# A change to a kernel

A Trainium2 kernel in Tile for eight cores. Each change is traced through the code before it is run; then its result is given, and at the end why.

## The inputs

From the reference program:

~~~python
D_MODEL = 1024
BATCH = 1
SEQ = 256
DEPTH = 2
CTX_LEN = 256
GRID_W = 64
N_DIFF_HEADS = 4
DIFF_HEAD_DIM = 64
DIFF_V_DIM = 2 * DIFF_HEAD_DIM
DIFF_WIDTH = N_DIFF_HEADS * DIFF_V_DIM
ROPE_FREQS = DIFF_HEAD_DIM // 4
ROPE_THETA = 10000.0
Q_BLOCK = 128
POOL_WINDOWS = (2, 4, 8, 16)
N_POOL_GROUPS = len(POOL_WINDOWS)
POOL_GROUP_DIM = D_MODEL // 8
POOL_WIDTH = N_POOL_GROUPS * POOL_GROUP_DIM
MIX_WIDTH = DIFF_WIDTH + POOL_WIDTH
MIX_IN_WIDTH = 3 * DIFF_WIDTH + POOL_WIDTH
CONV_WIDTH = 31
CONV_CH = D_MODEL
D_FF = 2816
N_MOD = 9
N_EVEN = (DEPTH + 1) // 2
N_ODD = DEPTH // 2
ALPHA = (2.0 * DEPTH) ** 0.25
BETA = (8.0 * DEPTH) ** -0.25
FFN_HALF = 0.5
LN_EPS = 1e-5
kernel_name = 'hybrid_diffattn_pool_conformer_dit'
_first_inputs = setup_float32
~~~

The reference program's inputs, by name, type and shape, before any split over the cores:

~~~text
x: bfloat16 [1, 256, 1024]
c: bfloat16 [1, 1024]
ctx: bfloat16 [1, 256, 1024]
c_ctx: bfloat16 [1024]
w_ada: bfloat16 [2, 1024, 9216]
b_ada: bfloat16 [2, 9216]
ln_g: bfloat16 [2, 3, 1024]
ln_b: bfloat16 [2, 3, 1024]
w_ffn_in: bfloat16 [2, 2, 1024, 5632]
w_ffn_out: bfloat16 [2, 2, 2816, 1024]
w_mix_in: bfloat16 [1, 1024, 2048]
w_mix_out: bfloat16 [1, 1024, 1024]
lam_q1: bfloat16 [1, 64]
lam_k1: bfloat16 [1, 64]
lam_q2: bfloat16 [1, 64]
lam_k2: bfloat16 [1, 64]
subln_g: bfloat16 [1, 128]
w_pool: bfloat16 [1, 4, 128, 128]
pool_scale: bfloat16 [1, 512]
w_c1: bfloat16 [1, 1024, 2048]
b_c1: bfloat16 [1, 2048]
w_dw: bfloat16 [1, 31, 1024]
b_dw: bfloat16 [1, 1024]
conv_ln_g: bfloat16 [1, 1024]
conv_ln_b: bfloat16 [1, 1024]
w_c2: bfloat16 [1, 1024, 1024]
b_c2: bfloat16 [1, 1024]
~~~

## The kernel

This version passes the check below. Parts that the changes do not touch are left out, as marked.

~~~python
import math
from contextlib import ExitStack
import ml_dtypes
import numpy as np
import concourse.bass as bass
from concourse import mybir
F32 = mybir.dt.float32
I32 = mybir.dt.int32
BF = mybir.dt.bfloat16
ALU = mybir.AluOpType
AF = mybir.ActivationFunctionType
AX = mybir.AxisListType
G8 = [list(range(8))]
ALPHA = math.sqrt(2.0)
# ... lines 15 to 19 left out
def _rope_tables():
# ... lines 21 to 27 left out
    src = np.where(pair == 0, p + 16, p - 16)
    rot[src, p] = np.where(pair == 0, -1.0, 1.0)
    return np.cos(ang).astype(np.float32), np.sin(ang).astype(np.float32), rot
def _pool_bands():
    out = np.zeros((8, 2, 128, 128), np.float32)
    for r in range(8):
        win, half = (2, 4, 8, 16)[r % 4], r // 4
        for c in range(128):
            pos = half * 128 + c
            lo, hi = max(pos - win // 2, 0), min(pos - win // 2 + win, 256)
# ... lines 38 to 42 left out
def kernel(tc, ins, outs):
# ... lines 44 to 46 left out
    hd = pid % 4
# ... lines 48 to 51 left out
    ET = mybir.EngineType
    with ExitStack() as es:
        sb = es.enter_context(tc.sbuf_pool(name="sb", bufs=1))
        wk = es.enter_context(tc.sbuf_pool(name="wk", bufs=2))
        pm = es.enter_context(tc.psum_pool(name="pm", bufs=3))
        py = es.enter_context(tc.psum_pool(name="py", bufs=2))
        pz = es.enter_context(tc.psum_pool(name="pz", bufs=2))
        pst = es.enter_context(tc.psum_pool(name="pst", bufs=1))
        def T(shape, dt, name):
            return sb.tile(shape, dt, name=name)
        def PS(shape, dt=F32, name="mm"):
            return pm.tile(shape, dt, name=name, tag="mm")
# ... lines 64 to 66 left out
            return ap.unsqueeze(1).to_broadcast([ap.shape[0], k, ap.shape[1]])
        def mrg(ap):
            return ap.rearrange("p k c t -> p k (c t)")
        V, A, PE = nc.vector, nc.scalar, nc.tensor
# ... lines 71 to 78 stand in the diff
        convr = T([128, 8, 2, 16], BF, "convr")
# ... lines 80 to 86 stand in the diff
        def sem():
            nsem[0] += 1
            return cc.sems[nsem[0] - 1]
        def allgather(dst, src, pat):
            s = sem()
            inc = cc.remote_dma_broadcast_einops(dst, src, remote_sem=s, repeat=pat)
            cc.wait_inc(s, inc, acquire=[dst])
        def alltoall(dst, src, pat):
            s = sem()
            inc = cc.remote_dma_broadcast_einops(dst, src, remote_sem=s, rearrange=pat)
# ... lines 97 to 100 left out
        stH = T([32, 128], BF, "stH")
        stA = T([128, 128], BF, "stA")
        stB = T([128, 128], BF, "stB")
        V.memset(stG[:], 0.0)
        V.memset(stH[:], 0.0)
        V.memset(stA[:], 0.0)
        V.memset(stB[:], 0.0)
        A.dma_start(out=mats[:], in_=c_mats[:])
        A.dma_start(out=stC[0:8, :], in_=ins["c"][:, :].rearrange("o (r f) -> (o r) f", f=128))
        A.dma_start(out=stC[8:16, :], in_=ins["c_ctx"][:].rearrange("(r f) -> r f", f=128))
        A.preload_act_table(AF.Silu)
        adA = wk.tile([128, 8, 1152], BF, name="adA", tag="ada", bufs=1)
        ad0, ad1a, ad1b = adA[:, :, 0:256], adA[:, :, 256:640], adA[:, :, 640:1152]
# ... lines 114 to 116 left out
        def ada_src(l, off, n):
            return ada[l].rearrange("(k p) n -> p k n", p=128)[:, :, bass.ds(pid * n + off, n)]
        def dma(out, in_, after=None):
            d = nc.sync.dma_start(out=out, in_=in_)
            if after is not None:
                tc.add_manual_dep(d.ins, after.ins.name,
                                  mybir.DependencyInfo(mybir.DependencyClass.Sync, mybir.DependencyReason.DATA),
                                  reason="release this group of loads")
            return d
# ... lines 126 to 129 left out
        def ba_rows(st, r, l, off, n):
            dma(st[r:r + n, :], ba[l, bass.ds(pid * n * 128 + off, n * 128)].rearrange("(r f) -> r f", f=128))
        ba_rows(stG, 0, 0, 0, 2)
        ba_rows(stG, 2, 0, 2048, 3)
        class Ffn:
            def __init__(self, l, i):
                self.w1 = wk.tile([128, 8, 2, 352], BF, name="w1", tag="w1", bufs=3)
                self.w2 = wk.tile([128, 3, 1024], BF, name="w2", tag="w2", bufs=3)
                self.src = ins["w_ffn_in"][l, i].rearrange("(k p) (g n) -> p k g n", p=128, g=2)[:, :, :, bass.ds(pid * 352, 352)]
                self.so = ins["w_ffn_out"][l, i]
            def load1(self, kk, g, after=None):
                dma(self.w1[:, kk:kk + 4, g, :], self.src[:, kk:kk + 4, g, :], after)
            def load2(self, after=None):
                dma(self.w2[:, 0:2, :], self.so[0:256, :].rearrange("(j p) n -> p j n", p=128), after)
                dma(self.w2[0:96, 2, :], self.so[256:352, :])
            def load(self, after=None):
                for i, (kk, g) in enumerate(((0, 0), (4, 0), (0, 1), (4, 1))):
                    self.load1(kk, g, after if i == 0 else None)
                self.load2()
        W = [Ffn(0, 0)]
# ... lines 150 to 152 left out
        ident = mats[:, 0, :]
# ... lines 154 to 159 left out
        def warm(n):
            ps = pst.tile([128, 512], F32, name="warm", tag="st")
            for _ in range(n):
                PE.matmul(ps[:], lhsT=junk[:, 0:128], rhs=junk[:], start=True, stop=True)
# ... lines 164 to 178 left out
        for dst, src in ((stA[18:66, :], ins["ln_g"][:].rearrange("l i (k f) -> (l i k) f", f=128)),
                         (stA[66:114, :], ins["ln_b"][:].rearrange("l i (k f) -> (l i k) f", f=128)),
                         (stA[114:122, :], ins["b_c2"][0].rearrange("(k f) -> k f", f=128)),
                         (stA[122:123, :], ins["subln_g"][:])):
            A.dma_start(out=dst, in_=src)
        def modvec(adw, ntile, bias, dst):
            ps = PS([128, ntile, 2])
            for t in range(ntile):
                for k in range(8):
                    PE.matmul(ps[:, t, :], lhsT=adw[:, k, t * 128:(t + 1) * 128], rhs=silc[:, :, k],
                              start=(k == 0), stop=(k == 7))
            loc = wk.tile([128, ntile, 2], F32, name="mloc", tag=f"mloc{ntile}", bufs=1)
            r = V.tensor_tensor(out=loc[:], in0=ps[:], in1=bc(bias, 2), op=ALU.add)
            allgather(dst[:].rearrange("p (r t) s -> p r t s", r=8), loc[:], "R p t s -> S p R t s")
            return r
        s0 = T([128, 8, 2], F32, "s0")
        def to_T(src, a, hi=None):
            ps = [pool.tile([128, 4, 128], BF, name="xT", tag=tag) for pool, tag in ((pm, "mm"), hi or (py, "y"))]
# ... lines 197 to 199 left out
        def mod_in(xt, s):
# ... lines 201 to 204 left out
            for k in range(4, 8):
                A.activation(hm[:, k, :], xt[1][:, k - 4, :], AF.Identity, bias=m0[:, k, s:s + 1], scale=s0[:, k, s:s + 1])
            return hm
        def own_resid(xt, name):
            h = T([128, 8, 16], F32, name)
            for i in range(2):
                V.tensor_scalar(out=h[:, 4 * i:4 * i + 4], in0=xt[i][:, :, bass.ds(pidv * 16, 16)], scalar1=ALPHA, scalar2=None, op0=ALU.mult)
            return h
        gt = T([128, 5, 8], F32, "gt")
        def gate(idx, src_ap, mul):
            V.tensor_scalar(out=gt[:, idx, :], in0=src_ap, scalar1=mul, scalar2=None, op0=ALU.mult)
            return gt[:, idx, :]
        class Chunk:
            def __init__(self, rhs, w, recv):
                self.rhs, self.w, self.recv = rhs, w, recv
            def g_mm(self, j, gu):
                m = 96 if j == 2 else 128
                if j == 0 and gu == 0:
                    self.a = wk.tile([128, 3, 128], BF, name="act", tag="act")
                    self.ps = {}
                if gu == 0:
                    self.ps[j] = PS([128, 2, 128])
                for k in range(8):
                    i = PE.matmul(self.ps[j][0:m, gu, :], lhsT=self.w.w1[:, k, gu, j * 128:j * 128 + m], rhs=self.rhs(k), start=(k == 0), stop=(k == 7))
                if (j, gu) == (1, 0):
                    self.mark = i
            def silu(self, j):
                m = 96 if j == 2 else 128
                self.sl = wk.tile([128, 128], F32, name="sl", tag="sl")
                A.activation(self.sl[0:m, :], self.ps[j][0:m, 0, :], AF.Silu)
            def mul(self, j):
                m = 96 if j == 2 else 128
                V.tensor_tensor(out=self.a[0:m, j, :], in0=self.sl[0:m, :], in1=self.ps[j][0:m, 1, :], op=ALU.mult)
            def mm1(self, j, mul=True):
                self.g_mm(j, 0)
                self.g_mm(j, 1)
                self.silu(j)
                if mul:
                    self.mul(j)
            def mm2(self, js):
                if 0 in js:
                    self.ys = [py.tile([128, 4, 128], F32, name="y", tag="y") for _ in range(2)]
                for d in range(8):
                    for j in js:
                        m = 96 if j == 2 else 128
                        self.end = PE.matmul(self.ys[d // 4][:, d % 4, :], lhsT=self.w.w2[0:m, j, d * 128:(d + 1) * 128], rhs=self.a[0:m, j, :],
                                  start=(j == 0 and d % 4 == 0), stop=(j == 2), skip_group_check=True)
            def send(self):
                part = wk.tile([128, 8, 8, 16], BF, name="part", tag="part")
                for hh in range(2):
# ... lines 255 to 273 stand in the diff
                if g is None:
                    self.zb, self.z = None, y
                    self.zbap = y
                    A.activation(self.zq[:], y, AF.Square)
                    return
# ... lines 279 to 284 stand in the diff
                self.z, self.zbap = z[:], self.zb[:]
            def stats(self):
                n = self.n
                self.st = pst.tile([128, n], F32, name="st", tag="st")
                self.mu = wk.tile([128, 2, n], F32, name="mu", tag=f"mu{n}", bufs=4)
                for dst, src in ((self.mean, self.zbap), (self.st[:], self.zq[:])):
                    for k in range(8):
                        PE.matmul(dst, lhsT=ones[:], rhs=src[:, k], start=(k == 0), stop=(k == 7))
# ... lines 293 to 299 stand in the diff
                self.zc = wk.tile([128, 8, n], F32, name="zc", tag=f"zc{n}", bufs=4 if n == 16 else 1)
                self.zg = wk.tile([128, 8, n], F32, name="zg", tag=f"zg{n}", bufs=2 if n == 16 else 1)
                V.scalar_tensor_tensor(out=v, in0=st[:], scalar=EPS, in1=self.mu[:, 1, :], op0=ALU.add, op1=ALU.subtract)
                for i, _ in enumerate(rsqrt(self.rs, v, (q[:, 2, :], q[:, 3, :]))):
                    if i == 0:
# ... lines 305 to 323 stand in the diff
        def vec8():
            nv[0] += 1
            return T([128, 8], F32, f"v8_{nv[0]}")
        xt = [to_T(xs, 0)]
        psG = PS([128, 32], BF)
        PE.transpose(psG[:], stG[:], ident[0:32, 0:32])
        vG = T([128, 5], F32, "vG")
        V.tensor_copy(out=vG[:], in_=psG[:, 0:5])
        loc = modvec(ad0, 2, vG[:, 0:2], m0)
        xt.append(to_T(xs, 1))
        warm(5)
        W[0].load1(4, 1, loc)
        W[0].load2()
        for kk in range(0, 8, 4):
# ... lines 338 to 343 stand in the diff
        latA = Chunk(lambda k: hml[0][:, k, :], W[0], a2as[0])
        latB = Chunk(lambda k: hml[1][:, k, :], W[0], a2as[1])
        for gu in range(2):
            for j in range(3):
                latA.g_mm(j, gu)
        for j in range(3):
            latA.silu(j)
            latA.mul(j)
        latA.mm2((0, 1))
        latA.mm2((2,))
        latA.send()
        loc = modvec(ad1a, 3, vG[:, 2:5], m1a)
        for kk in range(0, 8, 4):
            dma(ad1b[:, kk:kk + 4, :], ada_src(0, 5120, 512)[:, kk:kk + 4], loc if kk == 0 else None)
# ... lines 358 to 367 stand in the diff
        lamv = T([128, 4, 64], BF, "lamv")
        wpl = T([128, 128], BF, "wpl")
        def mod_affine(li, shift, scale):
            g, b = vec8(), vec8()
            V.scalar_tensor_tensor(out=g[:], in0=scale, scalar=1.0, in1=lng[:, li * 8:li * 8 + 8], op0=ALU.add, op1=ALU.mult)
            V.scalar_tensor_tensor(out=b[:], in0=scale, scalar=1.0, in1=lnb[:, li * 8:li * 8 + 8], op0=ALU.add, op1=ALU.mult)
            V.tensor_tensor(out=b[:], in0=b[:], in1=shift, op=ALU.add)
            return g, b
        vA = T([128, 128], F32, "vA")
        vH = T([128, 13], F32, "vH")
        lng, lnb = vA[:, 18:66], vA[:, 66:114]
# ... lines 379 to 405 stand in the diff
            mv["g0c"] = gate(1, m1a[:, 0:8, 1], 0.5)
        def mod0b():
            psA = PS([128, 128], BF)
            PE.transpose(psA[:], stA[:], ident)
            V.tensor_copy(out=vA[:], in_=psA[:])
# ... lines 411 to 420 stand in the diff
        def flatten(ev, i):
            V.tensor_copy(out=flat[:, i].rearrange("p k (r t) -> p k r t", r=8), in_=ev[:].rearrange("p r k t -> p k r t"))
        def ctx_in(a, hi):
            t = to_T(cs, a, hi)
# ... lines 425 to 433 stand in the diff
        dma(band[:], c_band[bass.ds(pid, 1)].rearrange("o a p t -> p (o a) t"))
# ... lines 435 to 461 stand in the diff
            for i in range(2):
                V.scalar_tensor_tensor(out=lamt[:], in0=lamv[:, 2 * i, :], scalar=1.0, in1=lamv[:, 2 * i + 1, :], op0=ALU.mult, op1=ALU.mult,
                                       accum_out=lams[:, i:i + 1])
            lame = T([128, 2], F32, "lame")
            nlam = T([128, 1], F32, "nlam")
            A.activation(lame[:], lams[:], AF.Exp)
            V.scalar_tensor_tensor(out=nlam[:], in0=lame[:, 1:2], scalar=-LAM0, in1=lame[:, 0:1], op0=ALU.add, op1=ALU.subtract)
            return nlam
        def proj(out, g, ev):
            for k in range(8):
                i = PE.matmul(out, lhsT=wmi[:, k, g, :], rhs=ev[:, :, k, :], start=(k == 0), stop=(k == 7))
            return i
        qT = T([128, 128], BF, "qT")
        kT = T([128, 4, 128], BF, "kT")
# ... lines 476 to 497 stand in the diff
            for k in range(8):
                i = PE.matmul(pv[:], lhsT=flat[:, a, k, :], rhs=wmi[:, k, 2:4, :].rearrange("p g n -> p (g n)"),
                              start=(k == 0), stop=(k == 7))
            A.copy(out=vs[:, a, :], in_=pv[:, 0:128])
            A.copy(out=us[:, a, :], in_=pv[:, 128:256])
            return i
        def ctx_k(a):
            pk = PS([128, 128])
            i = proj(pk[:], 1, evs[a])
            A.copy(out=kT[:, a, :], in_=pk[:])
            return i
        def ctx_v(a):
            pv = PS([128, 128])
            for k in range(8):
# ... lines 512 to 529 stand in the diff
            return ada_src(1, off, n)[:, :, c0:c1]
# ... lines 531 to 562 stand in the diff
            PE.matmul(sc[m][:, lo:hi, :], lhsT=qT[m * 64:(m + 1) * 64, :], rhs=kT[m * 64:(m + 1) * 64, lo:hi, :], start=True, stop=True)
# ... lines 564 to 587 stand in the diff
        for m in range(2):
            ppt = PS([128, 4, 128], BF)
            for kt in range(4):
                PE.transpose(ppt[:, kt, :], pex[:, m, kt * 128:(kt + 1) * 128], ident)
            if m == 0:
                V.tensor_copy(out=pT[:, m], in_=ppt[:])
# ... lines 594 to 604 stand in the diff
        V.scalar_tensor_tensor(out=o1[:], in0=po[1][:], scalar=sm[:, 11:12], in1=o0[:], op0=ALU.mult, op1=ALU.add)
        rr = T([128, 4], F32, "rr")
        V.scalar_tensor_tensor(out=o0[:], in0=o1[:], scalar=1.0 / 128.0, in1=o1[:], op0=ALU.mult, op1=ALU.mult, accum_out=rr[:, 0:1])
        A.activation(rr[:, 1:2], rr[:, 0:1], AF.Ln, bias=epsT[:])
        A.activation(rr[:, 2:3], rr[:, 1:2], AF.Exp, scale=-0.5)
        A.preload_act_table(AF.Silu)
        on = T([128, 128], BF, "on")
        V.tensor_scalar(out=on[:], in0=o1[:], scalar1=rr[:, 2:3], scalar2=1.0 - LAM0, op0=ALU.mult, op1=ALU.mult)
        pot = PS([128, 128], BF)
        PE.transpose(pot[:], on[:], ident)
        mk = V.tensor_scalar(out=mixs[:, :, 0, :], in0=pot[:].rearrange("p (s t) -> p s t", s=8),
# ... lines 616 to 624 stand in the diff
                for k in range(8):
                    PE.matmul(ps[:, d, :], lhsT=w[:, k, d * 128:(d + 1) * 128], rhs=rhs(k), start=(k == 0), stop=(k == 7))
# ... lines 627 to 652 stand in the diff
        for g in range(2):
            dma(wc1[:, :, g, :], srcc[:, :, g, :])
# ... lines 655 to 667 stand in the diff
        nbg = T([128, 1], F32, "nbg")
        V.tensor_scalar(out=nbg[:], in0=vB[:, 57:58], scalar1=0.5, scalar2=None, op0=ALU.mult)
        zp = T([128, 288], BF, "zp")
# ... lines 671 to 713 stand in the diff
        ca = T([128, 8, 32], F32, "ca")
        ln.norm(vB[:, 0:8])
        ln.out(ca[:], vB[:, 8:16])
# ... lines 717 to 727 stand in the diff
            fsb = wk.tile([16, 1024], BF, name="fsb", tag="fsb")
            for hh in range(2):
                pf = PS([16, 4, 128], BF)
                for k in range(4):
                    PE.transpose(pf[:, k, :], fin[:, 4 * hh + k, :], ident)
                if hh == 0:
                    A.copy(out=fsb[:, 0:512], in_=pf[:].rearrange("p k f -> p (k f)"))
                else:
# ... lines 736 to 749 stand in the diff
        emit(fin0, 0)
        f4[1].fold(g4, h5[:, :, 1, :])
        f4[1].ln.stats()
        emit(finish(f4[1], 1), 1)
~~~

## The check

Each version is built for the chip and then run in the instruction-level simulator with its race detector on. The run must end, and the outputs must be finite and agree with the reference within bounds. A version can fail by a data race, a semaphore race, a deadlock, NaN or inf, wrong values, a read of memory that it has not written, or a refusal by the build. The simulator fills memory that was never written with NaN and refuses most reads of bytes that still belong to an earlier tile. Tile gives a tile its slot at its first write; tiles of one tag take their slots in the order in which the code first writes them, while other ready work may be reordered; a deadlock over slots is found when the kernel is built.

## Change 1, to the kernel above

~~~diff
--- before.py
+++ after.py
@@ -71,8 +71,7 @@
         m0 = T([128, 16, 2], F32, "m0")
         m1a = T([128, 24, 2], F32, "m1a")
         m1b = T([128, 32, 2], F32, "m1b")
-        m2a = T([128, 16, 2], F32, "m2a")
-        m2 = T([128, 56, 2], F32, "m2")
+        m2 = T([128, 72, 2], F32, "m2")
         evs = [T([128, 8, 8, 16], BF, f"ev{i}") for i in range(4)]
         a2as = [T([128, 8, 8, 16], BF, f"a2a{i}") for i in range(4)]
         mixr = T([128, 8, 2, 16], BF, "mixr")
@@ -80,7 +79,7 @@
         outr = [T([128, 1024], BF, f"outr{i}") for i in range(2)]
         cc = es.enter_context(tc.collective(
             replica_groups=G8,
-            shared_outs=[t[:] for t in [m0, m1a, m1b, m2a, m2, mixr, convr] + outr + evs + a2as],
+            shared_outs=[t[:] for t in [m0, m1a, m1b, m2, mixr, convr] + outr + evs + a2as],
             sems=32))
         es.enter_context(tc.manual_schedule(engines={ET.PE, ET.SP, ET.DVE, ET.Activation}))
         nsem = [0]
@@ -255,19 +254,19 @@
                     src = self.ys[hh][:].rearrange("p k (s t) -> p s k t", s=8)
                     ks = slice(4 * hh, 4 * hh + 4)
                     if hh == 0:
-                        V.tensor_copy(out=part[:, :, ks, :], in_=src)
+                        self.sent = V.tensor_copy(out=part[:, :, ks, :], in_=src)
                     else:
-                        self.sent = A.copy(out=part[:, :, ks, :], in_=src)
+                        A.copy(out=part[:, :, ks, :], in_=src)
                 alltoall(self.recv[:], part[:], "R p S k t -> S p R k t")
-            def fold(self, g, hres):
+            def fold(self, g, hres, hook=None):
                 zt = pz.tile([128, 9, 16], F32, name="z", tag="z")
                 ps = zt[:, 0:8, :]
                 for r in range(8):
                     PE.matmul(ps.rearrange("p k t -> p (k t)"), lhsT=ident, rhs=self.recv[:, r].rearrange("p k t -> p (k t)"),
                               start=(r == 0), stop=(r == 7))
-                self.ln = Norm(ps, 16, zt[:, 8, :], g, hres)
+                self.ln = Norm(ps, 16, zt[:, 8, :], g, hres, hook)
         class Norm:
-            def __init__(self, y, n, mean, g=None, hres=None):
+            def __init__(self, y, n, mean, g=None, hres=None, hook=None):
                 self.n, self.mean = n, mean
                 self.zb = wk.tile([128, 8, n], BF, name="zb", tag=f"zb{n}")
                 self.zq = wk.tile([128, 8, n], BF, name="zq", tag=f"zq{n}")
@@ -279,6 +278,8 @@
                 t = wk.tile([128, 8, n], F32, name="zt", tag=f"zt{n}")
                 z = wk.tile([128, 8, n], F32, name="zs", tag=f"zs{n}")
                 V.tensor_tensor(out=t[:], in0=y, in1=bc(g, n), op=ALU.mult)
+                if hook is not None:
+                    hook()
                 V.tensor_tensor(out=self.zb[:], in0=t[:], in1=hres, op=ALU.add)
                 A.activation(self.zq[:], self.zb[:], AF.Square)
                 V.tensor_tensor(out=z[:], in0=t[:], in1=hres, op=ALU.add)
@@ -293,7 +294,9 @@
                     if dst is self.mean:
                         V.tensor_copy(out=self.mu[:, 0, :], in_=dst)
                         V.tensor_tensor(out=self.mu[:, 1, :], in0=self.mu[:, 0, :], in1=self.mu[:, 0, :], op=ALU.mult)
-            def norm(self, g, hook=None, at=3):
+            def norm(self, g, hooks=()):
+                hooks = dict(hooks)
+                self.last = hooks.pop(4, None)
                 n, st = self.n, self.st
                 q = wk.tile([128, 4, n], F32, name="nq", tag=f"nq{n}", bufs=4)
                 v, self.rs = q[:, 0, :], q[:, 1, :]
@@ -305,19 +308,21 @@
                         V.tensor_tensor(out=self.zc[:], in0=self.z, in1=bk(self.mu[:, 0, :], 8), op=ALU.subtract)
                     if i == 1:
                         V.tensor_tensor(out=self.zg[:], in0=self.zc[:], in1=bc(g, n), op=ALU.mult)
-                    if i == at and hook is not None:
-                        hook()
+                    if i in hooks:
+                        hooks[i]()
             def out(self, o, b):
                 V.tensor_tensor(out=self.zg[:], in0=self.zg[:], in1=bk(self.rs, 8), op=ALU.mult)
+                if self.last is not None:
+                    self.last()
                 self.done = V.tensor_tensor(out=o, in0=self.zg[:], in1=bc(b, self.n), op=ALU.add)
             def again(self, o, g, b):
                 n = self.n
                 V.tensor_tensor(out=self.zc[:], in0=self.zc[:], in1=bc(g, n), op=ALU.mult)
                 V.tensor_tensor(out=self.zc[:], in0=self.zc[:], in1=bk(self.rs, 8), op=ALU.mult)
                 V.tensor_tensor(out=o, in0=self.zc[:], in1=bc(b, n), op=ALU.add)
-            def send(self, gb, ev, hook=None, at=3):
+            def send(self, gb, ev, hooks=()):
                 hm = wk.tile([128, 8, self.n], BF, name="hmo", tag=f"hmo{self.n}")
-                self.norm(gb[0][:], hook, at)
+                self.norm(gb[0][:], hooks)
                 self.out(hm[:], gb[1][:])
                 allgather(ev, hm[:], "R p k t -> S p R k t")
         nv = [0]
@@ -338,6 +343,10 @@
             dma(ad1a[:, kk:kk + 4, :], ada_src(0, 2048, 384)[:, kk:kk + 4])
         for a in range(2):
             dma(cs[:, a], ins["ctx"][0, a * 128:(a + 1) * 128, :])
+        dma(stA[123:124, :], ins["pool_scale"][:, bass.ds(hd * 128, 128)])
+        ba_rows(stH, 0, 0, 5120, 4)
+        ba_rows(stH, 4, 1, 0, 2)
+        ba_rows(stH, 6, 1, 2048, 7)
         hl = [own_resid(t, f"hl{a}") for a, t in enumerate(xt)]
         V.tensor_scalar(out=s0[:], in0=m0[:, 8:16, :], scalar1=1.0, scalar2=None, op0=ALU.add)
         hml = [mod_in(t, 0) for t in xt]
@@ -358,10 +367,6 @@
         wmi = T([128, 8, 4, 128], BF, "wmi")
         srcm = ins["w_mix_in"][0].rearrange("(k p) (g n) -> p k g n", p=128, g=4)[:, :, :, bass.ds(hd * 128, 128)]
         dma(wmi[:, :, 1, :], srcm[:, :, 1, :])
-        dma(stA[123:124, :], ins["pool_scale"][:, bass.ds(hd * 128, 128)])
-        ba_rows(stH, 0, 0, 5120, 4)
-        ba_rows(stH, 4, 1, 0, 2)
-        ba_rows(stH, 6, 1, 2048, 7)
         dma(wmi[:, :, 0, :], srcm[:, :, 0, :])
         rope = T([128, 2, 256], F32, "rope")
         band = T([128, 2, 128], BF, "band")
@@ -379,27 +384,34 @@
         lnA = T([128, 2, 48], F32, "lnA")
         def resid(out, ln, li):
             ln.again(out, lnA[:, 0, li * 8:li * 8 + 8], lnA[:, 1, li * 8:li * 8 + 8])
-        def slot(cur, ln=None, fold=None, gb=None, ev=None, li=None, hout=None, early=(), late=False):
-            for j in range(2):
-                cur.mm1(j)
-                if len(early) > j:
-                    early[j]()
-                if j == int(late) and fold is not None:
-                    fold()
-            l = ln() if ln is not None else None
-            if l is not None and not late:
-                l.stats()
-            cur.mm1(2, l is None)
-            if l is not None:
-                if late:
-                    l.stats()
-                l.send(gb() if callable(gb) else gb, ev, lambda: cur.mul(2), 0 if late else 3)
+        def slot(cur, ln=None, fold=None, gb=None, ev=None, li=None, hout=None, early=(), late=False, nwarm=3):
+            if late:
+                for j in range(2):
+                    cur.mm1(j)
+                    if len(early) > j:
+                        early[j]()
+                fold(None)
+                cur.mm1(2, False)
+                ln().stats()
+                hooks = {0: lambda: cur.mul(2)}
+            else:
+                cur.mm1(0, False)
+                if fold is not None:
+                    fold(lambda: cur.mul(0))
+                else:
+                    cur.mul(0)
+                cur.mm1(1, False)
+                ln().stats()
+                cur.mm1(2, False)
+                hooks = {0: lambda: cur.mul(1), 4: lambda: cur.mul(2)}
+            ln().send(gb() if callable(gb) else gb, ev, hooks)
             cur.mm2((0, 1))
             cur.mm2((2,))
             cur.send()
-            warm(3)
+            if nwarm:
+                warm(nwarm)
             if hout is not None:
-                resid(hout, l, li)
+                resid(hout, ln(), li)
         mv = {}
         def mod0():
             mv["g0l"] = gate(0, m1a[:, 0:8, 0], 0.5)
@@ -411,10 +423,7 @@
             psH = PS([128, 32], BF)
             PE.transpose(psH[:], stH[:], ident[0:32, 0:32])
             V.tensor_copy(out=vH[:], in_=psH[:, 0:13])
-            V.tensor_scalar(out=lnA[:, 0, :], in0=lng, scalar1=ALPHA, scalar2=None, op0=ALU.mult)
-            V.tensor_scalar(out=lnA[:, 1, :], in0=lnb, scalar1=ALPHA, scalar2=None, op0=ALU.mult)
             mv["gbl"] = mod_affine(0, m1a[:, 8:16, 0], m1a[:, 16:24, 0])
-            mv["gbc"] = mod_affine(0, m1a[:, 8:16, 1], m1a[:, 16:24, 1])
             return mv["gbl"]
         hmc, hc = [], []
         flat = T([128, 4, 8, 128], BF, "flat")
@@ -425,9 +434,10 @@
             hmc.append(mod_in(t, 1))
             hc.append(own_resid(t, f"hc{a}"))
         h1 = T([128, 8, 2, 16], F32, "h1")
-        slot(latB, lambda: latA.ln, lambda: latA.fold(mv["g0l"], hl[0][:]), mod0b, evs[0][:], late=True,
+        slot(latB, lambda: latA.ln, lambda hk: latA.fold(mv["g0l"], hl[0][:], hk), mod0b, evs[0][:], late=True,
              early=(lambda: ctx_in(0, (pz, "z")), mod0))
-        g0l, g0c, gbl, gbc = (mv[n] for n in ("g0l", "g0c", "gbl", "gbc"))
+        g0l, g0c, gbl = (mv[n] for n in ("g0l", "g0c", "gbl"))
+        gbc = mod_affine(0, m1a[:, 8:16, 1], m1a[:, 16:24, 1])
         for g in (2, 3):
             dma(wmi[:, :, g, :], srcm[:, :, g, :], latB.sent if g == 2 else None)
         dma(rope[:], c_rope[:, :].rearrange("p (a t) -> p a t", a=2))
@@ -435,27 +445,35 @@
         dma(wpl[:], ins["w_pool"][0, bass.ds(hd, 1)].rearrange("o c d -> (o c) d"))
         for i, nm in enumerate(("lam_q1", "lam_k1", "lam_q2", "lam_k2")):
             dma(lamv[:, i, :], ins[nm][0, :].partition_broadcast(128))
-        ctxA = Chunk(lambda k: hmc[0][:, k, :], W[0], a2as[2])
-        ctxB = Chunk(lambda k: hmc[1][:, k, :], W[0], a2as[3])
-        slot(ctxA, lambda: latB.ln, lambda: latB.fold(g0l, hl[1][:]), gbl, evs[1][:], late=True,
-             early=(lambda: ctx_in(1, (pz, "z")),))
-        W.append(Ffn(0, 1))
-        W[1].load1(0, 0, ctxA.sent)
-        W[1].load1(4, 0)
-        modvec(ad1b, 4, vH[:, 0:4], m1b)
-        slot(ctxB, lambda: ctxA.ln, lambda: ctxA.fold(g0c, hc[0][:]), gbc, evs[2][:], late=True)
-        W[1].load1(0, 1, ctxB.sent)
-        W[1].load1(4, 1)
-        wmo = wk.tile([128, 8, 1024], BF, name="wmo", tag="wsq", bufs=1)
-        srco = ins["w_mix_out"][0].rearrange("(k p) n -> p k n", p=128)
-        dma(wmo[:, 0:2], srco[:, 0:2])
         dma(stB[0:8, :], ins["conv_ln_g"][0].rearrange("(k f) -> k f", f=128))
         dma(stB[8:16, :], ins["conv_ln_b"][0].rearrange("(k f) -> k f", f=128))
         dma(stB[16:47, :], ins["w_dw"][0][:, bass.ds(pid * 128, 128)])
         dma(stB[56:57, :], ins["b_c1"][:, bass.ds(pid * 128, 128)])
         dma(stB[57:58, :], ins["b_c1"][:, bass.ds(pid * 128 + 1024, 128)])
         dma(stB[58:59, :], ins["b_dw"][:, bass.ds(pid * 128, 128)])
-        A.preload_act_table_set("natural_log_exp_and_others")
+        ctxA = Chunk(lambda k: hmc[0][:, k, :], W[0], a2as[2])
+        ctxB = Chunk(lambda k: hmc[1][:, k, :], W[0], a2as[3])
+        slot(ctxA, lambda: latB.ln, lambda hk: latB.fold(g0l, hl[1][:], hk), gbl, evs[1][:], late=True,
+             early=(lambda: ctx_in(1, (pz, "z")),))
+        W.append(Ffn(0, 1))
+        W[1].load1(0, 0, ctxA.sent)
+        W[1].load1(4, 0)
+        modvec(ad1b, 4, vH[:, 0:4], m1b)
+        psB = PS([128, 64], BF)
+        PE.transpose(psB[:], stB[0:64, :], ident[0:64, 0:64])
+        vB = T([128, 64], F32, "vB")
+        V.tensor_copy(out=vB[:], in_=psB[:])
+        dwt = wk.tile([128, 31, 128], BF, name="dwt", tag="big8", bufs=1)
+        def dwt_part(lo, hi):
+            for t in range(lo, hi):
+                nc.gpsimd.tensor_scalar(out=dwt[:, t, :], in0=ident, scalar1=vB[:, 16 + t:17 + t], scalar2=None, op0=ALU.mult)
+        slot(ctxB, lambda: ctxA.ln, lambda hk: ctxA.fold(g0c, hc[0][:], hk), gbc, evs[2][:], late=True, nwarm=0)
+        dwt_part(0, 9)
+        W[1].load1(0, 1, ctxB.sent)
+        W[1].load1(4, 1)
+        wmo = wk.tile([128, 8, 1024], BF, name="wmo", tag="wsq", bufs=1)
+        srco = ins["w_mix_out"][0].rearrange("(k p) n -> p k n", p=128)
+        dma(wmo[:, 0:2], srco[:, 0:2])
         def lam():
             lamt = T([128, 64], F32, "lamt")
             lams = T([128, 2], F32, "lams")
@@ -476,22 +494,24 @@
         vs = T([128, 4, 128], BF, "vs")
         us = T([128, 2, 128], BF, "us")
         psq = pz.tile([128, 2, 128], F32, name="psq", tag="z")
-        def lat_qk(a):
+        def lat_k(a):
             pk = PS([128, 128])
             proj(pk[:], 1, evs[a])
             raw = wk.tile([128, 128], BF, name="raw", tag="raw")
             A.copy(out=raw[:], in_=pk[:])
             t1 = wk.tile([128, 128], F32, name="rt1", tag="rt1")
+            return raw, t1, pk
+        def rope_cos(t1, pk, a):
             V.tensor_tensor(out=t1[:], in0=pk[:], in1=rope[:, 0, a * 128:(a + 1) * 128], op=ALU.mult)
-            i = proj(psq[:, a, :], 0, evs[a])
-            return raw, t1, i
         def rotate(raw):
             pr = PS([128, 128])
             PE.matmul(pr[:], lhsT=mats[:, 1, :], rhs=raw[:], start=True, stop=True)
             return pr
-        def rope_add(out, t1, pr, sin):
+        def rope_sin(pr, sin):
             t2 = wk.tile([128, 128], F32, name="rt2", tag="rt2")
             V.tensor_tensor(out=t2[:], in0=pr[:], in1=sin, op=ALU.mult)
+            return t2
+        def rope_add(out, t1, t2):
             V.tensor_tensor(out=out, in0=t1[:], in1=t2[:], op=ALU.add)
         def lat_vu(a):
             pv = PS([128, 256])
@@ -512,18 +532,34 @@
                 PE.matmul(pv[:], lhsT=flat[:, a, k, :], rhs=wmi[:, k, 2, :], start=(k == 0), stop=(k == 7))
             (A.copy if a == 2 else V.tensor_copy)(out=vs[:, a, :], in_=pv[:])
         ad2 = wk.tile([128, 8, 1152], BF, name="ad2", tag="ada", bufs=1)
-        raw0, t10, mk = lat_qk(0)
-        raw1, t11, mk = lat_qk(1)
+        flatten(evs[0], 0)
+        flatten(evs[1], 1)
         half = pidv // 4
         qsrc = psq[:, bass.ds(half, 1), :].rearrange("p o t -> p (o t)")
-        flatten(evs[0], 0)
+        raw0, t10, pk0 = lat_k(0)
+        rope_cos(t10, pk0, 0)
+        proj(psq[:, 0, :], 0, evs[0])
+        raw1, t11, pk1 = lat_k(1)
         ctxB.fold(g0c, hc[1][:])
+        A.preload_act_table_set("natural_log_exp_and_others")
+        rope_cos(t11, pk1, 1)
+        proj(psq[:, 1, :], 0, evs[1])
+        pr0 = rotate(raw0)
+        t20 = rope_sin(pr0, rope[:, 1, 0:128])
+        rope_add(kT[:, 0, :], t10, t20)
+        ctxB.ln.stats()
+        pr1 = rotate(raw1)
         lat_vu(0)
-        flatten(evs[1], 1)
         qraw = wk.tile([128, 128], BF, name="raw", tag="qraw")
-        V.tensor_copy(out=qraw[:], in_=qsrc)
-        ctxB.ln.stats()
-        ctxB.ln.send(gbc, evs[3][:])
+        t1q = wk.tile([128, 128], F32, name="rt1", tag="rt1q")
+        tmp = {}
+        def sin1():
+            tmp[1] = rope_sin(pr1, rope[:, 1, 128:256])
+        ctxB.ln.send(gbc, evs[3][:], {
+            0: lambda: V.tensor_copy(out=qraw[:], in_=qsrc),
+            2: lambda: V.tensor_tensor(out=t1q[:], in0=qsrc, in1=rope[:, 0, bass.ds(half * 128, 128)], op=ALU.mult),
+            3: sin1, 4: lambda: rope_add(kT[:, 1, :], t11, tmp[1])})
+        dwt_part(9, 22)
         for kk in (2, 4, 6):
             dma(wmo[:, kk:kk + 2], srco[:, kk:kk + 2], ctxB.ln.done if kk == 2 else None)
         def ada2(off, n, c0, c1):
@@ -531,32 +567,11 @@
         dma(ad2[:, :, 0:256], ada2(0, 256, 0, 256))
         W[1].load2()
         dma(ad2[:, :, 256:704], ada2(2048, 896, 0, 448))
-        pr = rotate(raw0)
-        rope_add(kT[:, 0, :], t10, pr, rope[:, 1, 0:128])
-        pr = rotate(raw1)
-        rope_add(kT[:, 1, :], t11, pr, rope[:, 1, 128:256])
-        pr = rotate(qraw)
-        t1q = wk.tile([128, 128], F32, name="rt1", tag="rt1q")
-        V.tensor_tensor(out=t1q[:], in0=qsrc, in1=rope[:, 0, bass.ds(half * 128, 128)], op=ALU.mult)
-        rope_add(qT[:], t1q, pr, rope[:, 1, bass.ds(half * 128, 128)])
-        flatten(evs[2], 2)
         lat_vu(1)
         ctx_k(2)
-        psB = PS([128, 64], BF)
-        PE.transpose(psB[:], stB[0:64, :], ident[0:64, 0:64])
-        vB = T([128, 64], F32, "vB")
-        V.tensor_copy(out=vB[:], in_=psB[:])
-        nlam = lam()
-        dwt = wk.tile([128, 31, 128], BF, name="dwt", tag="big8", bufs=1)
-        def dwt_part(lo, hi):
-            for t in range(lo, hi):
-                nc.gpsimd.tensor_scalar(out=dwt[:, t, :], in0=ident, scalar1=vB[:, 16 + t:17 + t], scalar2=None, op0=ALU.mult)
-        dwt_part(0, 16)
-        pp = PS([128, 128])
-        for tt in range(2):
-            PE.matmul(pp[:], lhsT=us[:, tt, :], rhs=band[:, tt, :], start=(tt == 0), stop=(tt == 1))
-        pld = T([128, 128], BF, "pld")
-        V.tensor_copy(out=pld[:], in_=pp[:])
+        pr = rotate(qraw)
+        t2q = rope_sin(pr, rope[:, 1, bass.ds(half * 128, 128)])
+        rope_add(qT[:], t1q, t2q)
         sc = [py.tile([128, 4, 128], F32, name="sc", tag="y") for _ in range(2)]
         sm = T([128, 14], F32, "sm")
         def scores(m, lo, hi):
@@ -564,24 +579,31 @@
             return sc[m][:, lo:hi, :].rearrange("p a t -> p (a t)")
         for m in range(2):
             V.tensor_reduce(out=sm[:, m:m + 1], in_=scores(m, 0, 3), axis=AX.X, op=ALU.max)
+        flatten(evs[2], 2)
+        pp = PS([128, 128])
+        for tt in range(2):
+            PE.matmul(pp[:], lhsT=us[:, tt, :], rhs=band[:, tt, :], start=(tt == 0), stop=(tt == 1))
+        pld = T([128, 128], BF, "pld")
+        V.tensor_copy(out=pld[:], in_=pp[:])
         ctx_v(2)
-        pp2 = PS([128, 128])
-        PE.matmul(pp2[:], lhsT=wpl[:], rhs=pld[:], start=True, stop=True)
-        mixs = T([128, 8, 2, 16], BF, "mixs")
-        V.tensor_scalar(out=mixs[:, :, 1, :], in0=pp2[:].rearrange("p (s t) -> p s t", s=8),
-                        scalar1=vA[:, 123:124], scalar2=None, op0=ALU.mult)
+        warm(2)
         ctx_k(3)
         for m in range(2):
             V.tensor_reduce(out=sm[:, 2 + m:3 + m], in_=scores(m, 3, 4), axis=AX.X, op=ALU.max)
-        warm(3)
         V.tensor_tensor(out=sm[:, 4:6], in0=sm[:, 0:2], in1=sm[:, 2:4], op=ALU.max)
         V.tensor_scalar(out=sm[:, 6:8], in0=sm[:, 4:6], scalar1=-0.125, scalar2=None, op0=ALU.mult)
         pex = T([128, 2, 512], BF, "pex")
         for m in range(2):
             A.activation(pex[:, m, :], sc[m][:].rearrange("p a t -> p (a t)"), AF.Exp, bias=sm[:, 6 + m:7 + m], scale=0.125,
                          accum_out=sm[:, 8 + m:9 + m])
+        pp2 = PS([128, 128])
+        PE.matmul(pp2[:], lhsT=wpl[:], rhs=pld[:], start=True, stop=True)
+        mixs = T([128, 8, 2, 16], BF, "mixs")
         flatten(evs[3], 3)
         ctx_v(3)
+        V.tensor_scalar(out=mixs[:, :, 1, :], in0=pp2[:].rearrange("p (s t) -> p s t", s=8),
+                        scalar1=vA[:, 123:124], scalar2=None, op0=ALU.mult)
+        nlam = lam()
         pT = T([128, 2, 4, 128], BF, "pT")
         po = [pz.tile([128, 128], F32, name="po", tag="z") for _ in range(2)]
         rl = sm[:, 10:12]
@@ -594,11 +616,12 @@
             else:
                 A.copy(out=pT[:, m, 0:2], in_=ppt[:, 0:2, :])
                 V.tensor_copy(out=pT[:, m, 2:4], in_=ppt[:, 2:4, :])
-            for kt in range(4):
-                PE.matmul(po[m][:], lhsT=pT[:, m, kt, :], rhs=vs[:, kt, :], start=(kt == 0), stop=(kt == 3))
             V.reciprocal(out=sm[:, 10 + m:11 + m], in_=sm[:, 8 + m:9 + m])
             if m == 1:
                 V.tensor_tensor(out=sm[:, 11:12], in0=sm[:, 11:12], in1=nlam[:], op=ALU.mult)
+        for m in range(2):
+            for kt in range(4):
+                PE.matmul(po[m][:], lhsT=pT[:, m, kt, :], rhs=vs[:, kt, :], start=(kt == 0), stop=(kt == 3))
         o0 = T([128, 128], F32, "o0")
         o1 = T([128, 128], F32, "o1")
         V.tensor_scalar(out=o0[:], in0=po[0][:], scalar1=sm[:, 10:11], scalar2=None, op0=ALU.mult)
@@ -616,9 +639,7 @@
                         scalar1=vA[:, 122:123], scalar2=None, op0=ALU.mult)
         alltoall(mixr[:], mixs[:], "R p S c t -> S p R c t")
         dma(ad2[:, :, 704:1152], ada2(2048, 896, 448, 896), mk)
-        dwt_part(16, 31)
-        for a, c in enumerate((latA, latB)):
-            resid(h1[:, :, a, :], c.ln, 0)
+        dwt_part(22, 31)
         def square_mm(w, rhs, g5, hres, gb, evp):
             ps = pz.tile([128, 9, 32], F32, name="ysq", tag="z")
             for d in range(8):
@@ -627,26 +648,29 @@
             ln0 = Norm(ps[:, 0:8, 0:16], 16, ps[:, 8, 0:16], g5, hres[:, :, 0, :])
             ln0.stats()
             ln0.send(gb, evp)
-            warm(6)
             return ln0, Norm(ps[:, 0:8, 16:32], 16, ps[:, 8, 16:32], g5, hres[:, :, 1, :])
         mixv = mixr[:].rearrange("p (c h) x t -> p h x c t", c=2)
         gb = mod_affine(1, m1b[:, 8:16, 0], m1b[:, 16:24, 0])
         g2 = gate(2, m1b[:, 24:32, 0], 0.5)
         h2 = T([128, 8, 2, 16], F32, "h2")
+        for i in range(2):
+            V.tensor_scalar(out=lnA[:, i, :], in0=vA[:, 18 + 48 * i:66 + 48 * i], scalar1=ALPHA, scalar2=None, op0=ALU.mult)
+        for a, c in enumerate((latA, latB)):
+            resid(h1[:, :, a, :], c.ln, 0)
         lnm = square_mm(wmo, lambda k: mixv[:, k % 4, k // 4], m1b[:, 0:8, 0], h1, gb, evs[0][:])
-        modvec(ad2[:, :, 0:256], 2, vH[:, 4:6], m2a)
+        modvec(ad2, 9, vH[:, 4:13], m2)
+        warm(5)
         W.append(Ffn(1, 0))
         f2 = [Chunk(lambda k, a=a: evs[a][:, :, k, :], W[1], a2as[a]) for a in range(2)]
         f3 = [Chunk(lambda k, a=a: evs[2 + a][:, :, k, :], W[2], a2as[2 + a]) for a in range(2)]
         slot(f2[0], lambda: lnm[1], None, gb, evs[1][:], 1, h2[:, :, 1, :])
         resid(h2[:, :, 0, :], lnm[0], 1)
-        gb2 = mod_affine(2, m2a[:, 0:8, 0], m2a[:, 8:16, 0])
+        gb2 = mod_affine(2, m2[:, 0:8, 0], m2[:, 8:16, 0])
         W[2].load1(0, 0, f2[0].sent)
         for kk, g in ((4, 0), (0, 1), (4, 1)):
             W[2].load1(kk, g)
-        modvec(ad2[:, :, 256:1152], 7, vH[:, 6:13], m2)
         h3 = T([128, 8, 2, 16], F32, "h3")
-        slot(f2[1], lambda: f2[0].ln, lambda: f2[0].fold(g2, h2[:, :, 0, :]), gb2, evs[2][:], 2, h3[:, :, 0, :])
+        slot(f2[1], lambda: f2[0].ln, lambda hk: f2[0].fold(g2, h2[:, :, 0, :], hk), gb2, evs[2][:], 2, h3[:, :, 0, :])
         W[2].load2(f2[1].sent)
         wc1 = T([128, 8, 2, 128], BF, "wc1")
         srcc = ins["w_c1"][0].rearrange("(k p) (g n) -> p k g n", p=128, g=2)[:, :, :, bass.ds(pid * 128, 128)]
@@ -655,13 +679,13 @@
         wc2 = wk.tile([128, 8, 1024], BF, name="wc2", tag="wsq", bufs=1)
         srcw = ins["w_c2"][0].rearrange("(k p) n -> p k n", p=128)
         dma(wc2[:, 0:2], srcw[:, 0:2])
-        slot(f3[0], lambda: f2[1].ln, lambda: f2[1].fold(g2, h2[:, :, 1, :]), gb2, evs[3][:], 2, h3[:, :, 1, :])
+        slot(f3[0], lambda: f2[1].ln, lambda hk: f2[1].fold(g2, h2[:, :, 1, :], hk), gb2, evs[3][:], 2, h3[:, :, 1, :])
         for kk in (2, 4, 6):
             dma(wc2[:, kk:kk + 2], srcw[:, kk:kk + 2], f3[0].sent if kk == 2 else None)
-        g3 = gate(3, m2[:, 0:8, 0], 0.5)
-        gb3 = mod_affine(3, m2[:, 8:16, 0], m2[:, 16:24, 0])
+        g3 = gate(3, m2[:, 16:24, 0], 0.5)
+        gb3 = mod_affine(3, m2[:, 24:32, 0], m2[:, 32:40, 0])
         h4 = T([128, 8, 2, 16], F32, "h4")
-        slot(f3[1], lambda: f3[0].ln, lambda: f3[0].fold(g3, h3[:, :, 0, :]), gb3, evs[0][:], 3, h4[:, :, 0, :])
+        slot(f3[1], lambda: f3[0].ln, lambda hk: f3[0].fold(g3, h3[:, :, 0, :], hk), gb3, evs[0][:], 3, h4[:, :, 0, :])
         W.append(Ffn(1, 1))
         W[3].load1(0, 0, f3[1].sent)
         W[3].load1(4, 0)
@@ -671,43 +695,47 @@
         V.memset(zp[:, 0:15], 0.0)
         V.memset(zp[:, 271:288], 0.0)
         zcv = T([128, 8, 2, 16], BF, "zcv")
-        def glu(a):
+        def glu_mm(a):
             pa = [PS([128, 128]) for _ in range(2)]
             for g in (1, 0):
                 for k in range(8):
                     PE.matmul(pa[g][:], lhsT=wc1[:, k, g, :], rhs=evs[a][:, :, k, :], start=(k == 0), stop=(k == 7))
             sg = wk.tile([128, 128], F32, name="sg", tag="sg")
             A.activation(sg[:], pa[1][:], AF.Tanh, bias=nbg[:], scale=0.5)
+            return pa, sg
+        def glu(a, pa, sg):
             V.tensor_scalar(out=sg[:], in0=sg[:], scalar1=0.5, scalar2=0.5, op0=ALU.mult, op1=ALU.add)
             V.scalar_tensor_tensor(out=zp[:, 15 + a * 128:143 + a * 128], in0=pa[0][:], scalar=vB[:, 56:57], in1=sg[:], op0=ALU.add, op1=ALU.mult)
         def dwconv(pc, lo, hi, taps):
             for t in taps:
                 PE.matmul(pc[:, 0:hi - lo], lhsT=dwt[:, t, :], rhs=zp[:, t + lo:t + hi], start=(t == 0), stop=(t == 30))
         bdw = vB[:, 58:59]
-        glu(0)
+        gl = glu_mm(0)
         f3[1].fold(g3, h3[:, :, 1, :])
+        glu(0, *gl)
         pc = py.tile([128, 144], F32, name="pc", tag="y")
-        dwconv(pc, 0, 112, range(0, 12))
+        dwconv(pc, 0, 112, range(0, 3))
         f3[1].ln.stats()
         f3[1].ln.send(gb3, evs[1][:])
         W[3].load1(0, 1, f3[1].ln.done)
         W[3].load1(4, 1)
         W[3].load2()
-        dwconv(pc, 0, 112, range(12, 31))
+        dwconv(pc, 0, 112, range(3, 31))
+        warm(7)
         resid(h4[:, :, 1, :], f3[1].ln, 3)
         V.tensor_scalar(out=zcv[:, 0:7, 0, :], in0=pc[:, 0:112].rearrange("p (s t) -> p s t", t=16), scalar1=bdw, scalar2=None, op0=ALU.add)
         bg = vec8()
-        V.tensor_tensor(out=bg[:], in0=vA[:, 114:122], in1=m2[:, 24:32, 0], op=ALU.mult)
+        V.tensor_tensor(out=bg[:], in0=vA[:, 114:122], in1=m2[:, 40:48, 0], op=ALU.mult)
         h4b = T([128, 8, 2, 16], F32, "h4b")
         V.tensor_tensor(out=mrg(h4b[:]), in0=mrg(h4[:]), in1=bc(bg[:], 32), op=ALU.add)
-        glu(1)
+        glu(1, *glu_mm(1))
         pc = py.tile([128, 144], F32, name="pc", tag="y")
         dwconv(pc, 112, 256, range(31))
         V.tensor_scalar(out=zcv[:, 7, 0, :], in0=pc[:, 0:16], scalar1=bdw, scalar2=None, op0=ALU.add)
         V.tensor_scalar(out=zcv[:, :, 1, :], in0=pc[:, 16:144].rearrange("p (s t) -> p s t", t=16), scalar1=bdw, scalar2=None, op0=ALU.add)
         alltoall(convr[:], zcv[:], "R p S c t -> S p R c t")
-        gb = mod_affine(4, m2[:, 32:40, 0], m2[:, 40:48, 0])
-        g4 = gate(4, m2[:, 48:56, 0], 0.5)
+        gb = mod_affine(4, m2[:, 48:56, 0], m2[:, 56:64, 0])
+        g4 = gate(4, m2[:, 64:72, 0], 0.5)
         pcm = pz.tile([128, 32], F32, name="pcm", tag="z")
         ln = Norm(mrg(convr[:]), 32, pcm[:])
         ln.stats()
@@ -717,11 +745,11 @@
         cact = T([128, 8, 32], BF, "cact")
         A.activation(cact[:], ca[:], AF.Silu)
         h5 = T([128, 8, 2, 16], F32, "h5")
-        lnc = square_mm(wc2, lambda k: cact[:, k, :], m2[:, 24:32, 0], h4b, gb, evs[2][:])
+        lnc = square_mm(wc2, lambda k: cact[:, k, :], m2[:, 40:48, 0], h4b, gb, evs[2][:])
         f4 = [Chunk(lambda k, a=a: evs[2 + a][:, :, k, :], W[3], a2as[a]) for a in range(2)]
-        def finish(c, a, hook=None):
+        def finish(c, a, hooks=()):
             fin = wk.tile([128, 8, 16], BF, name="fin", tag="fin")
-            c.ln.norm(lng[:, 40:48], hook)
+            c.ln.norm(lng[:, 40:48], hooks)
             c.ln.out(fin[:], lnb[:, 40:48])
             return fin
         def emit(fin, a):
@@ -736,14 +764,15 @@
                     V.tensor_copy(out=fsb[:, 512:1024], in_=pf[:].rearrange("p k f -> p (k f)"))
             allgather(outr[a][:], fsb[:], "R p c -> S (R p) c")
             nc.sync.dma_start(out=outs[0][0, a * 128:(a + 1) * 128], in_=outr[a][:])
+        warm(6)
         slot(f4[0], lambda: lnc[1], None, gb, evs[3][:], 4, h5[:, :, 1, :])
         resid(h5[:, :, 0, :], lnc[0], 4)
-        f4[1].mm1(0)
-        f4[0].fold(g4, h5[:, :, 0, :])
-        f4[1].mm1(1)
+        f4[1].mm1(0, False)
+        f4[0].fold(g4, h5[:, :, 0, :], lambda: f4[1].mul(0))
+        f4[1].mm1(1, False)
         f4[0].ln.stats()
         f4[1].mm1(2, False)
-        fin0 = finish(f4[0], 0, lambda: f4[1].mul(2))
+        fin0 = finish(f4[0], 0, {0: lambda: f4[1].mul(1), 4: lambda: f4[1].mul(2)})
         f4[1].mm2((0, 1))
         f4[1].mm2((2,))
         f4[1].send()
~~~

### Trace

1. Hunks, in order.
- `m2a` goes, `m2` becomes `[128, 72, 2]`; `shared_outs` follows.
- `Chunk.send`: `self.sent` is now the DVE copy. `fold` and `Norm` gain `hook`.
- `norm` and `send` take a dict of hooks; key 4 runs inside `out`.
- `stA` row 123 and the `stH` loads move up; `stB` loads move up.
- `slot` is rewritten: delayed `mul`, tag "sl", tag "mm".
- `lnA` is computed later; `gbc` moves out of `mod0b`.
- `psB`, `vB`, `dwt` (tag "big8") move before the ctxB slot; `dwt_part` splits 0-9, 9-22, 22-31.
- Rope, scores, pool and `lam` are reordered.
- `modvec(ad2, 9, vH[:, 4:13], m2)` replaces two calls; `m2` reads are renumbered.
- `glu` splits, the tail uses the new hooks, warm counts change.

2. `self.sent`. Its users are `dma(..., latB.sent)`, `ctxA.sent` and the like, which only take `.ins`. The assignment stands in the `hh == 0` branch, which every `send` runs. The name is always bound before use.

3. Non-late `slot`: can the delayed `mul` deadlock? Tag "sl" has wk's 2 slots. Activation order is silu(0), Square, silu(1), silu(2). silu(2) needs the slot that `mul(0)` releases. DVE order is `t`, `mul(0)`, `zb`, `z`, the mean copies, `v`, `mul(1)`, ..., `mul(2)`. For its operands, `mul(0)` needs only silu(0) and the PE's two groups for j=0, all issued before the fold. `t` needs the fold matmuls, issued after `mm1(0)`. Square needs `zb`, after `mul(0)`; silu(0) stands ahead of Square. No cycle. Tag "mm" has 3 slots and j=0,1,2 take exactly three.

4. Late `slot` with `mod0b`: `psA` and `psH` need "mm" slots while `ps[2]` is held. `ps[0]` and `ps[1]` were released by `mul(0)` and `mul(1)` inside `mm1(j)`. `mul(2)` comes at hook 0 of `norm`. `gb()` is evaluated before `norm`, so `vA` is written ahead of `gb[0]`'s read.

5. Does anything read `lnA` early? `resid` is its only reader. The slots before `lnA`'s new place pass no `hout`, and `resid(h1...)` stands right after the loop writing both halves. The slice `18 + 48 * i:66 + 48 * i` gives 18:66 and 66:114, equal to `lng` and `lnb`. Tag "zc16" has 4 slots, first taken by latA, latB, ctxA, ctxB; `lnm` is the fifth, and its first write follows both `resid` calls on DVE. This closes.

6. `stB` to `vB`: the six row loads stand before `psB`; `V.memset(stB[:], 0.0)` covers the other rows. `dwt_part` reads `vB[:, 16 + t]`, t up to 30, column 46. The ranges 0-9, 9-22, 22-31 cover all 31 taps before `dwconv`. The operands of the GpSimd op are in SBUF. Another holder of "big8", if there is one, stands in lines left out.

7. The rope block on tag "mm": pk0, pk1, pr0, pr1, pv(0), pv(1), pk(2), pr(q). pr1 reuses pk0, whose readers are the `raw0` copy and `rope_cos(t10, pk0, 0)`, both earlier. pv(0) reuses pk1, read by the `raw1` copy and `rope_cos(t11, pk1, 1)`, which stands before the sine of pr0. pv(1) reuses pr0, read by `t20`. pk(2) and pr(q) may reuse pr1, read in `sin1` at hook 3, which comes earlier in DVE order, or pv(0), released by the Activation copies.
"rt2" has 2 slots: t20, tmp[1], t2q; t20 is released by its `rope_add`. Hook 4 runs after hook 3, so `tmp[1]` exists. `qraw` is written at hook 0 after both q projections; `rotate(qraw)` follows.

8. `psq` and the ctxB fold share tag "z", 2 slots. `psq` is first written by `proj(psq[:, 0, :], 0, evs[0])` ahead of the fold. The fold takes the slot of ctxA's tile, whose last readers belong to ctxA's own norm, already issued. The second q group's start clears has_written bits in psq's bank, as the Trainium skill's PSUM page says, but the first q group is finished by then, so its data stays. `po` takes those two slots after `qsrc` and the ctxB statistics have been read.

9. Attention tail: "mm" order pp2, pv(3), ppt0, ppt1. ppt1 may need pp2's slot; its reader, `mixs[:, :, 1, :]`, precedes both `pT` copies on DVE. `nlam` is made before the `rl` multiplication. `lamv` was loaded earlier. Fine.

10. The merged `modvec`. Shapes: `ps` is `[128, 9, 2]`, `adw[:, k, t*128:(t+1)*128]` reaches column 1152, equal to ad2's width; `vH[:, 4:13]` has nine columns, `m2` has 72 = 8 x 9. The build has no complaint here. All three ad2 loads precede it.

Is the gathered order the order the readers expect? The loads are unchanged: `ada2(0, 256, 0, 256)` slices at `pid * n + off`, so core r holds global tiles 2r and 2r+1 in columns 0:256. `ada2(2048, 896, 0, 448)` and `ada2(2048, 896, 448, 896)` give it tiles 16+7r to 22+7r in columns 256:1152. The biases match: `ba_rows(stH, 4, 1, 0, 2)` and `ba_rows(stH, 6, 1, 2048, 7)`.
`allgather(dst[:].rearrange("p (r t) s -> p r t s", r=8), ...)` puts local tile t of core r at index 9r+t.
- Core 0: indices 0,1 hold tiles 0,1; indices 2 to 8 hold tiles 16 to 22.
- Core 1: indices 9,10 hold tiles 2,3; 11 to 17 hold tiles 23 to 29.
- Core 7: indices 63,64 hold tiles 14,15; 65 to 71 hold tiles 65 to 71.

11. The readers. `gb2 = mod_affine(2, m2[:, 0:8, 0], m2[:, 8:16, 0])` replaces `m2a[:, 0:8]` and `m2a[:, 8:16]`, where r*2+t is the global tile. It now gets tiles 0,1,16..21 as shift, and 22,2,3,23..27 as scale. `g3` reads `m2[:, 16:24, 0]`, old `m2[:, 0:8]`, global tiles 16 to 23; it gets tiles 28,29,4,5,30..33. The readers count in global order, while the buffer is in core order. Only 0, 1 and 65 to 71 agree.
No printed line permutes the buffer, and `modvec`'s gather pattern is unchanged. The two orders agreed before because each gather had one contiguous block per core (m1a, 3 tiles from 2048; m1b, 4 from 5120); this one has two blocks. The modulation of the layer-1 stages is finite but belongs to other channels and roles.

12. The remaining places. `glu_mm(0)` holds two "mm" slots until `glu(0)`; the fold uses "z". `dwconv` ranges 0-3 and 3-31 cover 31 taps with one start and one stop. `finish` takes the hook dict, with the same order as in step 3. None of these stops the run.

13. Weighing: no cycle, unwritten read or illegal operand shows in the printed lines. The permuted `m2` is certain on every schedule, and shift, scale and gate are mixed between channels for the layer-1 branches that read it. The run is forecast to end with finite but wrong outputs. What remains uncertain is only whether the bounds could absorb it, which is unlikely.

Verdict before the run: it gives wrong values (chance of passing: 4 in 100).

### Result

The version read memory that it had not written, or went out of bounds.

~~~text
concourse.bass_interp.WorkerFailure: Worker process crashed during simulation: 1 (exit code 1), 2 (exit code 1), 3 (exit code 1), 4 (exit code 1), 5 (exit code 1), 6 (exit code 1), 7 (exit code 1), 8 (exit code 1)
Worker 1 raised RuntimeError: Attempt to read data for sbuf tensor sl_1580 (id: 175) accessed memory that's potentially conflicting with
- sl_1521 (line 232, id: 172)
~~~

## Trying a fix

A read of `sl_1580` meets bytes still held by `sl_1521`, a tile made in `silu`. `Chunk` keeps one `self.sl`, but the new `slot` and the tail run `silu(1)` and `silu(2)` before `mul(1)`. So `mul(1)` reads 128 rows of the j=2 tile, of which `silu(2)` wrote 96; rows 96 to 127 stay with the slot's earlier tile, likely that of j=0. Each `mul(j)` needs its own tile: a dict, like `self.ps`, serves every caller. Step 11's order fault in `m2` also remains. Index 9r+t must hold global tile 9r+t, which the readers already assume, so each core must load one block of 9 tiles, 1152 columns, with nine bias rows; this keeps the single gather.

~~~diff
--- before.py
+++ after.py
@@ -222,4 +222,5 @@
                     self.a = wk.tile([128, 3, 128], BF, name="act", tag="act")
                     self.ps = {}
+                    self.sl = {}
                 if gu == 0:
                     self.ps[j] = PS([128, 2, 128])
@@ -230,9 +231,9 @@
             def silu(self, j):
                 m = 96 if j == 2 else 128
-                self.sl = wk.tile([128, 128], F32, name="sl", tag="sl")
-                A.activation(self.sl[0:m, :], self.ps[j][0:m, 0, :], AF.Silu)
+                self.sl[j] = wk.tile([128, 128], F32, name="sl", tag="sl")
+                A.activation(self.sl[j][0:m, :], self.ps[j][0:m, 0, :], AF.Silu)
             def mul(self, j):
                 m = 96 if j == 2 else 128
-                V.tensor_tensor(out=self.a[0:m, j, :], in0=self.sl[0:m, :], in1=self.ps[j][0:m, 1, :], op=ALU.mult)
+                V.tensor_tensor(out=self.a[0:m, j, :], in0=self.sl[j][0:m, :], in1=self.ps[j][0:m, 1, :], op=ALU.mult)
             def mm1(self, j, mul=True):
                 self.g_mm(j, 0)
@@ -346,6 +347,5 @@
         dma(stA[123:124, :], ins["pool_scale"][:, bass.ds(hd * 128, 128)])
         ba_rows(stH, 0, 0, 5120, 4)
-        ba_rows(stH, 4, 1, 0, 2)
-        ba_rows(stH, 6, 1, 2048, 7)
+        ba_rows(stH, 4, 1, 0, 9)
         hl = [own_resid(t, f"hl{a}") for a, t in enumerate(xt)]
         V.tensor_scalar(out=s0[:], in0=m0[:, 8:16, :], scalar1=1.0, scalar2=None, op0=ALU.add)
@@ -565,7 +565,7 @@
         def ada2(off, n, c0, c1):
             return ada_src(1, off, n)[:, :, c0:c1]
-        dma(ad2[:, :, 0:256], ada2(0, 256, 0, 256))
+        dma(ad2[:, :, 0:256], ada2(0, 1152, 0, 256))
         W[1].load2()
-        dma(ad2[:, :, 256:704], ada2(2048, 896, 0, 448))
+        dma(ad2[:, :, 256:704], ada2(0, 1152, 256, 704))
         lat_vu(1)
         ctx_k(2)
@@ -639,5 +639,5 @@
                         scalar1=vA[:, 122:123], scalar2=None, op0=ALU.mult)
         alltoall(mixr[:], mixs[:], "R p S c t -> S p R c t")
-        dma(ad2[:, :, 704:1152], ada2(2048, 896, 448, 896), mk)
+        dma(ad2[:, :, 704:1152], ada2(0, 1152, 704, 1152), mk)
         dwt_part(22, 31)
         def square_mm(w, rhs, g5, hres, gb, evp):
~~~

Each `mul(j)` now reads exactly the rows its own `silu(j)` wrote. `mul(0)` frees a slot of tag "sl" before `silu(2)`, so two slots suffice, with j=1 and j=2 the only pair held. Eight blocks of 1152 columns give 9216, the 72 tiles of `m2` in global order; the bias rows 4 to 12 match `vH[:, 4:13]`. The risk left is a fault in the reordered parts that the early stop hid, which weighs modestly. Chance of passing: 86 in 100.

The patched version passed the check.

The run confirms that the per-j tiles and the nine-tile load together pass; neither hunk group was tested alone, and the patched version was not run on a chip. The patch cures the fault and gives up no part of the change. In the cause, "the new `slot`" holds only where `late` is false. In the forecast, "the only pair held" is false: where no fold stands between them, as in a non-late `slot` with `fold` None, `silu(1)` need not wait for `mul(0)`, so j=0 and j=1 can be held together.

## Why change 1 failed

The deciding rule comes from the code: `mul(j)` reads whatever `self.sl` names when it is called, and each `silu` rebinds that name. The kernel before the change was protected because it delayed only `mul(2)`, whose tile was the latest one bound.

A chip would be harmed (not run): rows 0 to 95 would take silu of the wrong gate group and the remaining rows stale data. That follows from the code.

The second fault's rule: a gather that puts local tile t of core r at 9r+t gives global order only where core r loads the contiguous block of nine tiles that starts at tile 9r.

The trace in hindsight. Step 3 went wrong. It checked that "`mul(0)` needs only silu(0)" and placed `mul(1)` and `mul(2)` in DVE order, but it never asked which tile `mul(1)` reads. It treated "sl" as if it were indexed by j, although the printed `in0=self.sl[0:m, :]` carries no j. Step 12 repeated this for `finish`, whose hooks delay `f4[1].mul(1)` in the same way, and concluded that nothing stops the run. Its claim that `glu_mm(0)` holds two "mm" slots until `glu(0)` is also inexact, though harmless: the last read of `pa[1]` is the Tanh inside `glu_mm`, so only `pa[0]` is held that long. The claim in step 13 that no unwritten read shows was therefore false.

The `m2` permutation of steps 10 and 11 recounts correctly and stands as a second fault. The first run stopped before its values were compared, and no run had it as the only fault left. The patched version does not have it: `ba_rows(stH, 4, 1, 0, 9)` and the `ada2(0, 1152, ...)` loads give each core nine contiguous tiles.

To carry over. When a change defers a call past later calls on the same object, check what each attribute it reads is bound to at the time it runs, and whether the rows read match the rows written to that tile.
